# A change to a kernel

A Trainium2 kernel in raw Bass. Each change is traced through the code before it is run; then its result is given, and at the end why.

## The inputs

From the reference program:

~~~python
D_MODEL = 1024
BATCH = 1
SEQ = 256
DEPTH = 2
HEAD_DIM = 64
SB_HEADS = D_MODEL // 256
SB_WIDTH = SB_HEADS * HEAD_DIM
CV_WIDTH = D_MODEL // 4
CV_KERNEL = 31
DL_HEADS = D_MODEL // 128
DL_WIDTH = DL_HEADS * HEAD_DIM
MIX_WIDTH = SB_WIDTH + CV_WIDTH + DL_WIDTH
IN_WIDTH = 3 * SB_WIDTH + 2 * CV_WIDTH + 3 * DL_WIDTH
DL_PATTERN = ((128, 1), (512, 4), (2048, 16))
BLOCK = 128
ROPE_THETA = 10000.0
N_MEM = 256
X_HEADS = 4
X_HEAD_DIM = D_MODEL // X_HEADS
D_FF = 2816
FFN_KERNEL = 3
EPS = 1e-6
kernel_name = 'hybrid_stickbreak_conformer_dilated'
_drawn_inputs = setup_inputs
def setup_inputs(seed: int = 0) -> dict:
    key = jax.random.key(seed)
    ks = jax.random.split(key, 32)
    f32 = jnp.float32
    def dense(k, shape, fan_in):
        return jax.random.normal(k, shape, f32) * (fan_in ** -0.5)
    def gain(k, shape):
        return 1.0 + 0.02 * jax.random.normal(k, shape, f32)
    def bias(k, shape):
        return 0.02 * jax.random.normal(k, shape, f32)
    offset = jax.random.randint(ks[2], (BATCH, 1), 0, 1024, dtype=jnp.int32)
    positions = (offset + jnp.arange(SEQ, dtype=jnp.int32)[None, :]).astype(jnp.int32)
    return {
        'x': jax.random.normal(ks[0], (BATCH, SEQ, D_MODEL), f32),
        'mem': jax.random.normal(ks[1], (BATCH, N_MEM, D_MODEL), f32),
        'positions': positions,
        'mix_norm_pre': gain(ks[3], (DEPTH, D_MODEL)),
        'w_in': dense(ks[4], (DEPTH, D_MODEL, IN_WIDTH), D_MODEL),
        'cv_w': dense(ks[5], (DEPTH, CV_KERNEL, CV_WIDTH), CV_KERNEL),
        'cv_b': bias(ks[6], (DEPTH, CV_WIDTH)),
        'cv_ln_g': gain(ks[7], (DEPTH, CV_WIDTH)),
        'cv_ln_b': bias(ks[8], (DEPTH, CV_WIDTH)),
        'cv_pw_w': dense(ks[9], (DEPTH, CV_WIDTH, CV_WIDTH), CV_WIDTH),
        'cv_pw_b': bias(ks[10], (DEPTH, CV_WIDTH)),
        'w_out': dense(ks[11], (DEPTH, MIX_WIDTH, D_MODEL), MIX_WIDTH),
        'mix_norm_post': gain(ks[12], (DEPTH, D_MODEL)),
        'x_norm_pre': gain(ks[13], (DEPTH, D_MODEL)),
        'mem_norm': gain(ks[14], (DEPTH, D_MODEL)),
        'x_wq': dense(ks[15], (DEPTH, D_MODEL, D_MODEL), D_MODEL),
        'x_wk': dense(ks[16], (DEPTH, D_MODEL, D_MODEL), D_MODEL),
        'x_wv': dense(ks[17], (DEPTH, D_MODEL, D_MODEL), D_MODEL),
        'x_wo': dense(ks[18], (DEPTH, D_MODEL, D_MODEL), D_MODEL),
        'x_norm_post': gain(ks[19], (DEPTH, D_MODEL)),
        'ffn_norm_pre': gain(ks[20], (DEPTH, D_MODEL)),
        'ffn_w_up': dense(ks[21], (DEPTH, D_MODEL, 2 * D_FF), D_MODEL),
        'ffn_conv_w': dense(ks[22], (DEPTH, FFN_KERNEL, 2 * D_FF), FFN_KERNEL),
        'ffn_conv_b': bias(ks[23], (DEPTH, 2 * D_FF)),
        'ffn_w_down': dense(ks[24], (DEPTH, D_FF, D_MODEL), D_FF),
        'ffn_norm_post': gain(ks[25], (DEPTH, D_MODEL)),
    }
def setup_inputs(seed=0):
    import zlib
    import numpy as np
    out = dict(_drawn_inputs(seed))
    spreads = {}
    factors = {'cv_ln_g': 3.689,
     'cv_ln_b': 4.655,
     'mix_norm_post': 2.884,
     'x_norm_pre': 3.329,
     'x_norm_post': 3.29,
     'ffn_norm_pre': 2.988,
     'ffn_conv_b': 2.858,
     'ffn_norm_post': 4.114,
     'cv_pw_b': 2.975}
    for name, (base, spread) in spreads.items():
        noise = np.random.default_rng([zlib.crc32(name.encode()), seed]).standard_normal(out[name].shape)
        drawn = base * np.exp(spread * noise) if base else spread * noise
        out[name] = jnp.asarray(drawn.astype(out[name].dtype))
    for name, factor in factors.items():
        out[name] = (out[name] * factor).astype(out[name].dtype)
    return out
~~~

## The kernel

This version passes the check below. Parts that the changes do not touch are left out, as marked.

~~~python
from contextlib import ExitStack
import numpy as np
import concourse.bass as bass
from concourse import mybir
F32 = mybir.dt.float32
F32R = mybir.dt.float32r
BF16 = mybir.dt.bfloat16
I32 = mybir.dt.int32
ACT = mybir.ActivationFunctionType
ALU = mybir.AluOpType
AX_X = mybir.AxisListType.X
P = 128
DEPTH = 2
D = 1024
SEQ = 256
TOK = SEQ // P
KC = D // P
HD = 64
SB_W, CV_W, DL_W = 256, 256, 512
# ... lines 20 to 23 left out
X_HEADS = 4
EPS = 1e-6
NT = 512
HALF = HD // 2
UNITS = 2
GW = UNITS * NT
PER_TILE = KC // UNITS
# ... lines 31 to 33 left out
G_IN = G_WK0 + PER_TILE
G_DLQ, G_CV, G_DLK, G_DLV, G_SBQK, G_SBV = (G_IN + i * PER_TILE for i in range(6))
# ... lines 36 to 39 left out
G_XQ = G_WV1 + PER_TILE
G_XO = G_XQ + 2 * PER_TILE
G_UP = G_XO + 2 * PER_TILE
G_DOWN = G_UP + UP_TILES * PER_TILE
GROUPS = G_DOWN + 2 * DOWN_GROUPS
RING = 4
AHEAD = RING - 1
# ... lines 47 to 67 left out
AW = 3 * P
CC_ID = 0
CC_FRQ = CC_ID + P
CC_TRI = CC_FRQ + HALF
CC_ONE = CC_TRI + P
CC_SB = CC_ONE + P
CC_NEG = CC_SB + 2 * AW
CC_MUL = CC_NEG + AW
CC = CC_MUL + AW
MEM_G, MIX_PRE, MIX_POST, X_PRE, X_POST, FFN_PRE, FFN_POST = range(7)
class Chain:
    def __init__(self, engine, sem):
        self.engine, self.sem, self.n = engine, sem, 0
    def link(self, instruction):
        self.n += 1
        instruction.then_inc(self.sem, 1)
        self.engine.wait_ge(self.sem, self.n)
# ... lines 85 to 87 left out
    def __init__(self, sem, per_layer, before=0, unit=1):
        self.sem, self.per_layer, self.before, self.unit = sem, per_layer, before, unit
    def at(self, layer, n):
        return (layer * self.per_layer + (self.before + n)) * self.unit
def hybrid_trunk(nc, x, mem, pos, consts, gains, params, pw, stream, out):
    with ExitStack() as ctx:
        def sb(name, cols, dt=F32):
            return ctx.enter_context(nc.sbuf_tensor(name, [P, cols], dt))
        def signal(name, per_layer, before=0, unit=1):
            return Signal(ctx.enter_context(nc.semaphore(name)), per_layer, before, unit)
# ... lines 98 to 116 left out
        oT_hi = sb("oT_hi", KC * SEQ, F32R)
        oT_lo = sb("oT_lo", KC * SEQ, F32R)
# ... lines 119 to 127 left out
        V_hi = xT[:, 0:TOK * D]
# ... lines 129 to 132 left out
        cst = sb("cst", CC)
# ... lines 134 to 149 left out
        zs, sp, tt = (sb_a[:, i * 2 * AW:(i + 1) * 2 * AW] for i in range(3))
# ... lines 151 to 159 left out
        sbT = part(4 * SEQ).rearrange("p (c n) -> p c n", c=4)
# ... lines 161 to 185 left out
        acc2 = [ctx.enter_context(nc.psum_tensor(f"acc{s}", [P, TOK, NT], F32)) for s in range(2)]
        accs = [[a[:, t] for t in range(TOK)] for a in acc2]
        psA = ctx.enter_context(nc.psum_tensor("psAB", [P, 2, NT], F32))
        psAB = [psA[:, 0], psA[:, 1]]
        psC = ctx.enter_context(nc.psum_tensor("psCD", [P, 2, NT], F32))
        psCD = [psC[:, 0], psC[:, 1]]
# ... lines 192 to 197 left out
            return up_pair(j, n // 2)[:, n % 2]
# ... lines 199 to 204 stand in the diff
        gain_rows = arena[0:KC, 4 * D + NT + 3 * P:4 * D + NT + 4 * P]
# ... lines 206 to 211 stand in the diff
        tri = signs[:, 0:P]
        ones = signs[:, P:2 * P]
        sbmask = cst[:, CC_SB:CC_SB + 2 * AW]
        negm = cst[:, CC_NEG:CC_NEG + AW]
        mult = cst[:, CC_MUL:CC_MUL + AW]
# ... lines 217 to 219 left out
        w_used = signal("w_used", GROUPS, before=RING)
        mem0_in = signal("mem0_in", 0, before=1, unit=16)
        mem1_in = signal("mem1_in", 0, before=1, unit=16)
        head_in = signal("head_in", 0, before=1, unit=16)
# ... lines 224 to 231 left out
        gain0_cols = signal("gain0_cols", 0, before=1)
        diag_set = signal("diag_set", 0, before=TOK)
# ... lines 234 to 240 stand in the diff
        gpost_in = signal("gpost_in", 3, before=1, unit=16)
# ... lines 242 to 244 left out
        mem_sq = signal("mem_sq", 0, before=TOK)
# ... lines 246 to 254 left out
        h_sq = signal("h_sq", 3 * 2 * TOK)
# ... lines 256 to 258 left out
        xt_tr = signal("xt_tr", 3 * 2 * TOK)
        xt_hi = signal("xt_hi", 3 * 2 * TOK)
        xt_lo = signal("xt_lo", 3 * 2 * TOK)
# ... lines 262 to 286 left out
        sbT_in = signal("sbT_in", 2)
# ... lines 288 to 297 left out
        zs_ready = signal("zs_ready", 2)
# ... lines 299 to 326 left out
        xo_hi = signal("xo_hi", X_HEADS)
        xo_lo = signal("xo_lo", X_HEADS)
# ... lines 329 to 338 left out
        dve_chain = ctx.enter_context(nc.semaphore("dve_chain"))
        act_chain = ctx.enter_context(nc.semaphore("act_chain"))
        out_done = signal("out_done", 0, before=2 * TOK, unit=16)
        def st(i, n=1):
            return stat[:, i:i + n]
        S_HSQ, S_HMS, S_HRS, S_H0, S_YSQ, S_YMS, S_YRS, S_Y0, S_POW = 0, 4, 6, 8, 10, 14, 16, 18, 20
        S_MX, S_NB, S_DEN, S_RDEN = 24, 32, 40, 48
# ... lines 346 to 355 stand in the diff
            return v[:, 0:TOK * D].rearrange("p (m n) -> p m n", m=2)[:, :, hd * 2 * P:(hd + 1) * 2 * P]
# ... lines 357 to 389 left out
        def _(pool):
# ... lines 391 to 400 left out
            def before_sub_layer(l, i, t):
                pool.wait_ge(h_ms.sem, h_ms.at(l, TOK * i + t + 1))
                rsqrt(S_HRS + t, S_HMS + t).then_inc(h_rs.sem, 1)
            pool.dma_start(posi[:, :], pos).then_inc(pos_in.sem, 16)
            for l in range(DEPTH):
# ... lines 406 to 415 stand in the diff
            for l in range(DEPTH):
                def turn(i):
                    for t in range(TOK):
                        pool.wait_ge(y_ms.sem, y_ms.at(l, TOK * i + t + 1))
                        rsqrt(S_YRS + t, S_YMS + t).then_inc(y_rs.sem, 1)
                        if not ends(l, i):
                            before_sub_layer(l, i + 1, t)
                if l:
# ... lines 424 to 431 stand in the diff
                gain(gpre, gpre_in, l, X_PRE)
# ... lines 433 to 453 left out
        def _(act):
            own = Chain(act, act_chain)
            def memory_base(t):
                for b in range(2):
                    act.wait_ge(mt_tr.sem, 2 * t + b + 1)
                    act.activation(memn[:, t * D + b * NT:t * D + (b + 1) * NT], psCD[b], ACT.Copy).then_inc(mt_base.sem, 1)
            def memory_hi(l, t, n0=0):
                for b in range(2):
                    act.wait_ge(mt_scaled.sem, mt_scaled.at(l, n0 + 2 * t + b + 1))
                    act.activation(chunks(mT_hi, b, t), blocks(mem_scaled(t, b)), ACT.Copy).then_inc(mt_hi.sem, 1)
            def split_group(l, g):
                s = g % RING
                act.wait_ge(raw_in[s].sem, raw_in[s].at(l, g // RING + 1))
                act.wait_ge(w_used.sem, w_used.at(l, used_before(g)))
                act.activation(home(g)[0], raw[:, s * GW:(s + 1) * GW], ACT.Copy).then_inc(w_hi.sem, 1)
            def squares_h(l, i, t):
                for n in range(2):
                    cols = slice(t * D + n * NT, t * D + (n + 1) * NT)
# ... lines 472 to 507 stand in the diff
                    upto = min(upto, GROUPS * (DEPTH - l) - 1)
                    for g in range(split_to[0], upto + 1):
                        split_group(l, g)
                    split_to[0] = max(split_to[0], upto + 1)
# ... lines 512 to 514 left out
                def squares_first(bank_set, g_end):
                    act.wait_ge(w_used.sem, w_used.at(l, g_end))
# ... lines 517 to 558 left out
                def transposed_in(dst, src, g_end, arrived):
                    act.wait_ge(w_used.sem, w_used.at(l, g_end))
                    for b in range(2):
                        act.activation(dst[:, b * 2 * SEQ:(b + 1) * 2 * SEQ], src[b], ACT.Copy).then_inc(arrived.sem, 1)
# ... lines 563 to 601 left out
                def keep_hi(c):
                    act.wait_ge(sp_ready.sem, sp_ready.at(l, c + 1))
                    act.activation(sp_hi[:, :], sp, ACT.Copy).then_inc(sp_hi_in.sem, 1)
# ... lines 605 to 607 left out
                g_wk0, g_dlq, g_cv = first_groups(l)
                if l:
                    input_hi(0, 0)
                    split(6)
                    transposed_in(KT[:, 0:4 * SEQ], psAB, g_wk0 + PER_TILE, KT_in)
                    split(g_dlq + PER_TILE - 1)
                    input_hi(0, 1)
# ... lines 615 to 621 stand in the diff
                    memory_base(1)
                    split(g_cv + PER_TILE + 1)
                    memory_hi(0, 1, -2 * TOK)
                split(g_cv + PER_TILE - 1 + AHEAD)
# ... lines 626 to 628 left out
                act.wait_ge(w_used.sem, w_used.at(l, g_cv + PER_TILE))
                def columns(dst, ready, arrived):
                    for t in range(TOK):
                        act.wait_ge(ready.sem, ready.at(l, t + 1))
                        act.activation(dst[:, :, t * P:(t + 1) * P], blocks(psCD[t]), ACT.Copy).then_inc(arrived.sem, 1)
                if l:
                    act.activation(sig, accs[1][1][:, :], ACT.Sigmoid).then_inc(cv_sig.sem, 1)
# ... lines 636 to 657 left out
                for t in range(TOK):
                    if not l:
                        act.wait_ge(h_rs.sem, t + 1)
                    act.activation(dlv[:, t * NT:(t + 1) * NT], accs[1][t][:, :], ACT.Copy,
                                   scale=1.0 if l else st(S_HRS + t)).then_inc(dlv_in.sem, 1)
# ... lines 663 to 671 left out
                split(G_SBQK + 3 + AHEAD)
# ... lines 673 to 675 left out
                exp_pair(3)
# ... lines 677 to 684 stand in the diff
                split(G_SBV + 1 + AHEAD)
                keep_hi(0)
                act.wait_ge(w_used.sem, w_used.at(l, G_SBV + PER_TILE // 2))
                for t in range(TOK):
                    rows_t = slice(t * SB_W, (t + 1) * SB_W)
                    e = act.activation(sbv[:, rows_t], accs[1][0][:, rows_t], ACT.Copy, scale=1.0 if l else st(S_HRS + t))
# ... lines 691 to 735 left out
                def xp_columns(hd):
                    act.wait_ge(xp_tr.sem, xp_tr.at(l, hd + 1))
                    if hd:
                        act.wait_ge(xo_done.sem, xo_done.at(l, hd))
                    act.activation(xpT_hi[:, :], psCD[0][:, :], ACT.Copy).then_inc(xpT_in.sem, 1)
                def values_hi(hd):
                    act.wait_ge(V_in.sem, V_in.at(l, 2 * TOK))
                    act.wait_ge(w_used.sem, w_used.at(l, G_XQ + PER_TILE + 2))
# ... lines 744 to 750 stand in the diff
                    act.activation(mT_hi[:, cols], KT[:, cols], ACT.Copy).then_inc(k_hi.sem, 1)
# ... lines 752 to 754 left out
                for t in range(TOK):
                    act.wait_ge(rows_tr.sem, rows_tr.at(l, t + 1))
                    act.activation(by_chunk(qT_hi)[:, 0:4, t * P:(t + 1) * P], blocks(psCD[t]), ACT.Copy).then_inc(qT_in.sem, 1)
# ... lines 758 to 762 left out
                def queries_hi(b, done, n):
                    act.wait_ge(done.sem, done.at(l, n))
                    act.activation(qT_hi[:, (4 + 2 * b) * SEQ:(6 + 2 * b) * SEQ], accs[1][b][:, :],
                                   ACT.Copy).then_inc(qT_in.sem, 1)
                queries_hi(0, q_half, 1)
                xp_columns(0)
# ... lines 769 to 776 stand in the diff
                split(G_XO + AHEAD)
                split(G_XO + 2 + AHEAD)
                crossed_hi(2)
                xp_columns(3)
                split(G_XO + 4 + AHEAD)
# ... lines 782 to 843 left out
        def _(dve):
            own = Chain(dve, dve_chain)
            dve.memset(ones0, 1.0).then_inc(ones_set.sem, 1)
            tiny = lambda c: st(c, TOK)
            def split_group(l, g):
                s = g % RING
                cols = slice(s * GW, (s + 1) * GW)
                dve.wait_ge(w_hi.sem, w_hi.at(l, g + 1))
                hi, lo = home(g)
                dve.tensor_tensor(lo, raw[:, cols], hi.bitcast(F32), ALU.subtract).then_inc(w_lo.sem, 1)
# ... lines 854 to 883 left out
            def memory_scale(t):
                rows = slice(t * D, (t + 1) * D)
                dve.wait_ge(mem_rs.sem, mem_rs.at(0, t - TOK + 1))
                dve.tensor_scalar(xn[:, rows], memn[:, rows], st(S_MRS + t), None, ALU.mult).then_inc(mg_done.sem, 1)
            def memory_gain(l, t):
                for b in range(2):
                    dve.wait_ge(mt_base.sem, 2 * t + b + 1)
                    cols = mem_cols[:, l * KC + 4 * b:l * KC + 4 * b + 4].unsqueeze(2).to_broadcast([P, 4, P])
                    dve.tensor_tensor(blocks(mem_scaled(t, b)), blocks(memn[:, t * D + b * NT:t * D + (b + 1) * NT]), cols,
                                      ALU.mult).then_inc(mt_scaled.sem, 1)
# ... lines 894 to 898 left out
            def norm_input(l, i, t):
                dve.wait_ge(h_sq.sem, h_sq.at(l, 2 * TOK * i + 2 * t + 1))
                own.link(dve.tensor_scalar(st(S_H0 + t), st(S_HSQ + 2 * t), 1.0 / D, EPS, ALU.mult, ALU.add))
                dve.wait_ge(h_sq.sem, h_sq.at(l, 2 * TOK * i + 2 * (t + 1)))
                dve.scalar_tensor_tensor(st(S_HMS + t), st(S_HSQ + 2 * t + 1), 1.0 / D, st(S_H0 + t),
                                         ALU.mult, ALU.add).then_inc(h_ms.sem, 1)
            def norm_scale(l, i, t, n_gain):
                dve.wait_ge(gpre_in.sem, gpre_in.at(l, n_gain))
                dve.wait_ge(h_rs.sem, h_rs.at(l, TOK * i + t + 1))
                for n in range(2):
# ... lines 909 to 918 stand in the diff
            def roots_diagonal(t):
                dve.wait_ge(head_in.sem, 16)
                dve.wait_ge(h_rs.sem, t + 1)
                dve.tensor_scalar(diag[:, t * P:(t + 1) * P], ident, st(S_HRS + t), None,
                                  ALU.mult).then_inc(diag_set.sem, 1)
            def first_angles_scaled():
                dve.wait_ge(trig_ready.sem, 1)
                for t in range(TOK):
                    cols = slice(2 * t * HALF, 2 * (t + 1) * HALF)
                    own.link(dve.tensor_scalar(trig0[:, cols], trig[:, cols], st(S_HRS + t), None, ALU.mult))
# ... lines 929 to 944 stand in the diff
                    upto = min(upto, GROUPS * (DEPTH - l) - 1)
                    for g in range(split_to[0], upto + 1):
                        split_group(l, g)
                    split_to[0] = max(split_to[0], upto + 1)
                def input_lo(i, t):
                    for b in range(2):
                        dve.wait_ge(xt_hi.sem, xt_hi.at(l, 2 * TOK * i + 2 * t + b + 1))
                        dve.tensor_tensor(x_chunks(1, b, t), blocks(psCD[b]),
                                          x_chunks(0, b, t).bitcast(F32), ALU.subtract).then_inc(xt_lo.sem, 1)
# ... lines 954 to 1086 left out
                def conv_taps(lo, hi):
                    for j in range(lo, hi):
                        for c in range(2):
# ... lines 1090 to 1093 left out
                            else:
                                dve.wait_ge(own.sem, own.n - (0 if j == CV_K - 1 and c else 1))
                            e = dve.scalar_tensor_tensor(acc, src, w, acc, ALU.mult, ALU.add)
                            if j < CV_K - 1:
                                own.n += 1
                                e.then_inc(own.sem, 1)
                            else:
                                e.then_inc(conv_done.sem, 1)
# ... lines 1102 to 1109 stand in the diff
                def keep_lo(c):
                    dve.wait_ge(sp_hi_in.sem, sp_hi_in.at(l, c + 1))
                    dve.tensor_tensor(sp_lo[:, :], sp, sp_hi[:, :].bitcast(F32), ALU.subtract).then_inc(sp_lo_in.sem, 1)
                def sb_between(c):
# ... lines 1114 to 1116 left out
                    view = lambda a: a.rearrange("p (h n) -> p h n", h=2)
                    dve.tensor_tensor(view(tt), psA[:, :, 0:AW], view(zs), ALU.add).then_inc(t_ready.sem, 1)
                g_wk0, g_dlq, g_cv = first_groups(l)
# ... lines 1120 to 1127 left out
                else:
# ... lines 1129 to 1140 stand in the diff
                    split(g_cv + PER_TILE)
# ... lines 1142 to 1144 left out
                    dve.tensor_copy(root_row, psAB[1][:, 0:SEQ]).then_inc(root_row_in.sem, 1)
                    split(g_cv + PER_TILE + 1)
                    memory_lo(0, 1, -2 * TOK)
                    angles()
# ... lines 1149 to 1155 stand in the diff
                    dve.tensor_tensor(gated_rows, by_half(accs[1][0][:, :]), by_half(sig), ALU.mult).then_inc(gpad_in.sem, 1)
                else:
                    dve.wait_ge(root_row_in.sem, 1)
                    dve.wait_ge(w_used.sem, w_used.at(l, g_cv + PER_TILE))
                    dve.tensor_tensor(by_half(sig), by_half(accs[1][1][:, :]), by_token(2), ALU.mult).then_inc(gate_scaled.sem, 1)
                    own.link(dve.tensor_tensor(gated_rows, by_half(accs[1][0][:, :]), by_token(2), ALU.mult))
                    dve.wait_ge(cv_sig.sem, cv_sig.at(l, 1))
                    dve.tensor_tensor(gated_rows, gated_rows, by_half(sig), ALU.mult).then_inc(gpad_in.sem, 1)
# ... lines 1164 to 1201 left out
                split(G_SBQK + 2 + AHEAD)
# ... lines 1203 to 1205 left out
                scores_max(3)
# ... lines 1207 to 1212 stand in the diff
                split(G_SBV + AHEAD)
# ... lines 1214 to 1286 left out
                def values_lo(hd):
                    dve.wait_ge(v_hi.sem, v_hi.at(l, hd + 1))
                    dve.tensor_tensor(of_head(V_lo, hd), of_head(V, hd), of_head(V_hi, hd).bitcast(F32),
                                      ALU.subtract).then_inc(v_lo.sem, 1)
                def xp_lo(hd):
                    dve.wait_ge(xpT_in.sem, xpT_in.at(l, hd + 1))
                    dve.tensor_tensor(xpT_lo[:, :], psCD[0][:, :], xpT_hi[:, :].bitcast(F32),
                                      ALU.subtract).then_inc(xp_lo_in.sem, 1)
# ... lines 1295 to 1301 stand in the diff
                    queries_lo_rows(t)
# ... lines 1303 to 1310 left out
                xp_lo(0)
# ... lines 1312 to 1320 stand in the diff
                values_lo(2)
# ... lines 1322 to 1330 stand in the diff
                turn_to_up()
# ... lines 1332 to 1394 left out
        def _(pe):
            pe.nop().then_inc(w_used.sem, RING)
            pe.wait_ge(idle_set.sem, 1)
            def flip(dst, src, n=4):
                for i in range(n):
                    e = pe.transpose(dst[:, i * P:(i + 1) * P], src[:, i * P:(i + 1) * P], ident)
                return e
# ... lines 1402 to 1405 left out
            def first_memory(t):
                pe.wait_ge(mg_done.sem, mg_done.at(0, t - TOK + 1))
                for b in range(2):
                    if t:
                        pe.wait_ge(mt_base.sem, b + 1)
                    else:
                        pe.wait_ge(xt_lo.sem, 2 * TOK - 1 + b)
                    flip(psCD[b], xn[:, t * D + b * NT:t * D + (b + 1) * NT]).then_inc(mt_tr.sem, 1)
# ... lines 1414 to 1421 stand in the diff
                              start=True, stop=True)
            def spread_roots():
                pe.wait_ge(ones_set.sem, 1)
                for t in range(TOK):
# ... lines 1426 to 1438 stand in the diff
                    per = GW // width
                    for g in range(g0, g0 + groups):
# ... lines 1441 to 1452 left out
                        e.then_inc(w_used.sem, 1)
                def transposed_product(g0, groups, rhs, outs, k0=0, k_of=KC):
                    hi, lo, step = rhs
                    for g in range(g0, g0 + groups):
                        s = g % RING
                        pe.wait_ge(w_lo.sem, w_lo.at(l, g + 1))
                        for u in range(UNITS):
                            k = k0 + (g - g0) * UNITS + u
                            toks = slice(k * step, k * step + SEQ)
                            for c in range(4):
                                cols = slice(s * GW + u * NT + c * P, s * GW + u * NT + (c + 1) * P)
                                dst = feature_chunk(outs, c)[:, 0:SEQ]
# ... lines 1465 to 1580 left out
                def dl_values(c):
                    pe.wait_ge(pT_in.sem, pT_in.at(l, 2 * c + 2))
                    for r in range(2):
                        o, v0 = accs[1][1][r * HD:(r + 1) * HD, :], (2 * c + r) * HD
# ... lines 1585 to 1604 left out
                def sb_values(c, bank):
                    pe.wait_ge(a_ready.sem, a_ready.at(l, c + 1))
                    for r in range(2):
                        o, v0 = bank[r * HD:(r + 1) * HD, :], (2 * c + r) * HD
# ... lines 1609 to 1613 left out
                g_wk0, g_dlq, g_cv = first_groups(l)
# ... lines 1615 to 1621 left out
                else:
                    def first_pass(which, g, t):
                        hi_w, hi_x = which
# ... lines 1625 to 1630 stand in the diff
                            e = pe.matmul(acc[0][t], xT[:, 2 * k * SEQ + a0:2 * k * SEQ + a0 + P],
                                          w[:, g * GW + u * NT:g * GW + (u + 1) * NT],
                                          start=k == 0 and hi_w and hi_x, stop=k == KC - 1 and (not hi_x if t else not hi_w))
                        return e
                    both_hi, low_x, low_w = (True, True), (True, False), (False, True)
# ... lines 1636 to 1659 stand in the diff
                else:
                    transposed_product(g_cv, 1, X, acc[1])
                    memory_gains()
                    first_memory(0)
                    transposed_product(g_cv + 1, 1, X, acc[1], k0=2)
# ... lines 1665 to 1697 left out
                def stick_values(t):
                    for g in range(G_SBV, G_SBV + PER_TILE // 2):
                        if not t:
                            pe.wait_ge(w_lo.sem, w_lo.at(l, g + 1))
                        for u in range(2 * UNITS):
                            k = (g - G_SBV) * 2 * UNITS + u
                            cols = slice(g % RING * GW + u * SB_W, g % RING * GW + (u + 1) * SB_W)
                            dst = accs[1][0][:, t * SB_W:(t + 1) * SB_W]
# ... lines 1706 to 1769 left out
                def x_scores(hd):
                    if hd >= 2:
                        pe.wait_ge(xe_done.sem, xe_done.at(l, hd - 1))
                    for t in range(TOK):
                        for i in range(2):
                            dst, at = psAB[hd % 2][:, t * SEQ:(t + 1) * SEQ], (2 * hd + i) * SEQ
# ... lines 1776 to 1780 left out
                def x_flip(hd):
                    pe.wait_ge(xp_ready.sem, xp_ready.at(l, hd + 1))
                    for m in range(2):
                        for t in range(TOK):
                            e = pe.transpose(psCD[0][:, m * SEQ + t * P:m * SEQ + (t + 1) * P],
                                             xp[:, hd % 2, t, m * P:(m + 1) * P], ident)
# ... lines 1787 to 1797 stand in the diff
                            pe.matmul(dst, V_lo[:, v0:v0 + P], p_hi, start=False, stop=False)
                    pe.wait_ge(xp_lo_in.sem, xp_lo_in.at(l, hd + 1))
# ... lines 1800 to 1806 stand in the diff
                    pe.wait_ge(w_lo.sem, w_lo.at(l, g + 1))
                    for u in units:
                        k = KC - UNITS + u
                        x_hi, x_lo = (xT[:, (2 * k + part) * SEQ:(2 * k + part + 1) * SEQ] for part in range(2))
                        for c in range(2 * b, 2 * b + 2):
                            cols = slice(g % RING * GW + u * NT + c * P, g % RING * GW + u * NT + (c + 1) * P)
                            dst = feature_chunk(acc[1], c)[:, 0:SEQ]
# ... lines 1814 to 1828 left out
                last_queries(G_XQ + PER_TILE + 3, 1, range(1, UNITS)).then_inc(w_used.sem, 1)
# ... lines 1830 to 1836 left out
                def wo(hd, n, t):
                    at = wo_groups.index((hd, n))
                    if not t:
                        pe.wait_ge(w_lo.sem, w_lo.at(l, G_XO + at + 1))
                    e = one_tile(G_XO + at, O, acc[n][t], 2 * hd, t, hd == 0, hd == X_HEADS - 1)
                    if t:
# ... lines 1843 to 1860 stand in the diff
                wo(3, 0, 0)
# ... lines 1862 to 1867 left out
                def up(i, t):
# ... lines 1869 to 1872 left out
                    if k0 % 4 == 0:
                        pe.wait_ge(xt_lo.sem, xt_lo.at(l, 4 * TOK + 2 * t + k0 // 4 + 1))
# ... lines 1875 to 1955 left out
    before = np.concatenate([np.arange(SEQ)[None, :] > i, j > i], axis=1)
# ... lines 1957 to 1984 left out
~~~

## The check

Each version is built for the chip and then run in the instruction-level simulator with its race detector on. The run must end, and the outputs must be finite and agree with the reference within bounds. A version can fail by a data race, a semaphore race, a deadlock, NaN or inf, wrong values, a read of memory that it has not written, or a refusal by the build. The simulator fills memory that was never written with NaN and refuses most reads of bytes that still belong to an earlier tile.

## Change 1, to the kernel above

~~~diff
--- before.py
+++ after.py
@@ -199,6 +199,7 @@
         def up_pair(j, n):
             return ((psC, acc2[1]) if j % 2 == 0 else (psA, acc2[0]))[n]
         attended = accs[1][1][:, 0:SEQ]
+        crossed_bank = [psCD[1], accs[0][1][:, :]]
         y_banks = [[a[:, :] for a in accs[0]], [a[:, :] for a in accs[1]], psAB]
         ones0 = arena[:, 4 * D + NT:4 * D + NT + P]
         diag = arena[:, 4 * D + NT + P:4 * D + NT + 3 * P]
@@ -206,6 +207,7 @@
         root_row = gpre[:, 0:SEQ]
         trig0 = gpre[:, SEQ:SEQ + TOK * 2 * HALF]
         gain0 = gpre[:, SEQ + TOK * 2 * HALF:SEQ + TOK * 2 * HALF + KC]
+        first_bank = lambda t, b: (psAB if t else psCD)[b]
         by_token = lambda n: root_row.unsqueeze(1).to_broadcast([P, n, SEQ])
         mem_gains = gpost[0:DEPTH * KC, 0:P]
         ident = cst[:, CC_ID:CC_ID + P]
@@ -234,7 +236,7 @@
         root_spread = signal("root_spread", 0, before=1)
         root_row_in = signal("root_row_in", 0, before=1)
         gate_scaled = signal("gate_scaled", 0, before=1)
-        sbT_raw = signal("sbT_raw", 0, before=2)
+        x0_hi_rest = signal("x0_hi_rest", 0, before=1)
         gpre_in = signal("gpre_in", 3, unit=16)
         mem_gains_in = signal("mem_gains_in", 0, before=1, unit=16)
         mem_gains_tr = signal("mem_gains_tr", 0, before=1)
@@ -346,10 +348,13 @@
         S_BN, S_MV, S_LMS, S_LRS = 56, 68, 72, 74
         S_XMX, S_XNB, S_XDEN, S_XRD = 76, 80, 84, 88
         S_MMS, S_MRS = 92, 94
+        S_KRS = S_MMS
         def x_chunks(part, b, t):
             return xT_part(part)[:, 4 * b:4 * b + 4, t * P:(t + 1) * P]
         def chunks(buf, b, t):
             return buf[:, :].rearrange("p (c n) -> p c n", c=KC)[:, 4 * b:4 * b + 4, t * P:(t + 1) * P]
+        def by_half(a):
+            return a.rearrange("p (c n) -> p c n", c=2)
         def blocks(ps, n=4):
             return ps[:, 0:n * P].rearrange("p (c n) -> p c n", c=n)
         def of_head(v, hd):
@@ -406,10 +411,10 @@
                 pool.dma_start(mem_gains[l * KC:(l + 1) * KC, :],
                                gains[l, MEM_G, :].rearrange("(k n) -> k n", k=KC)).then_inc(mem_gains_in.sem, 16)
             for t in range(TOK):
-                before_sub_layer(0, 0, t)
-            for t in range(TOK):
                 pool.wait_ge(mem_ms.sem, mem_ms.at(0, t - TOK + 1))
                 rsqrt(S_MRS + t, S_MMS + t).then_inc(mem_rs.sem, 1)
+            for t in range(TOK):
+                before_sub_layer(0, 0, t)
             load_params(0)
             pool.wait_ge(mem_gains_tr.sem, 1)
             gain(gpost, gpost_in, 0, MIX_POST)
@@ -424,8 +429,6 @@
                     pool.wait_ge(xn_ready.sem, xn_ready.at(l, 2 * TOK))
                 else:
                     pool.wait_ge(root_row_in.sem, 1)
-                    pool.wait_ge(sbT_raw.sem, 2)
-                    pool.tensor_tensor(sbT, sbT, by_token(4), ALU.mult).then_inc(sbT_in.sem, 2)
                     pool.wait_ge(gpad_in.sem, 1)
                     pool.wait_ge(k_roped.sem, TOK)
                     pool.wait_ge(sbT_in.sem, 2)
@@ -472,36 +475,34 @@
                     act.wait_ge(h_ready.sem, h_ready.at(l, 2 * TOK * (i - 1) + 2 * t + n + 1))
                     act.activation(junk[:, cols], h[:, cols], ACT.Square, accum_out=st(S_HSQ + 2 * t + n)).then_inc(h_sq.sem, 1)
             def squares_x(t):
+                act.wait_ge(mem_sq.sem, mem_sq.at(0, t + 1 - TOK))
                 for n in range(2):
                     act.wait_ge((x1_in if t else x0_in[n]).sem, 16)
                     cols = slice(t * D + n * NT, t * D + (n + 1) * NT)
                     act.activation(junk[:, cols], h[:, cols], ACT.Square, accum_out=st(S_HSQ + 2 * t + n)).then_inc(h_sq.sem, 1)
             def squares_memory(t, landed):
-                act.wait_ge(h_sq.sem, h_sq.at(0, 2 * TOK))
                 act.wait_ge(landed.sem, 16)
                 act.activation(junk[:, t * D:(t + 1) * D], memn[:, t * D:(t + 1) * D], ACT.Square,
                                accum_out=st(S_YSQ + t)).then_inc(mem_sq.sem, 1)
-            def first_input_hi(t, b):
+            def first_input_hi(t, b, n=4):
                 act.wait_ge(gain0_cols.sem, 1)
                 act.wait_ge(xt_tr.sem, 2 * t + b + 1)
-                for c in range(4):
-                    e = act.activation(x_chunks(0, b, t)[:, c], blocks(psCD[b])[:, c], ACT.Copy,
+                for c in range(n):
+                    e = act.activation(x_chunks(0, b, t)[:, c], blocks(first_bank(t, b))[:, c], ACT.Copy,
                                        scale=gain0[:, 4 * b + c:4 * b + c + 1])
                 e.then_inc(xt_hi.sem, 1)
+            act.dma_start(cst[:, 0:CC_TRI], consts[:, 0:CC_TRI]).then_inc(head_in.sem, 16)
             act.dma_start(gain_rows, gains[0, MIX_PRE, :].rearrange("(k p) -> k p", p=P)).then_inc(gain0_in.sem, 16)
-            act.dma_start(cst[:, 0:CC_TRI], consts[:, 0:CC_TRI]).then_inc(head_in.sem, 16)
             act.wait_ge(half_set.sem, 1)
             own.link(act.activation(junk[:, 0:1], st(S_POW), ACT.Sin))
-            first_input_hi(0, 0)
+            first_input_hi(0, 0, 2)
             split_group(0, 0)
+            split_group(0, 1)
             first_input_hi(0, 1)
-            split_group(0, 1)
-            for b in range(2):
-                first_input_hi(1, b)
+            first_input_hi(1, 0)
             split_group(0, 2)
             split_group(0, 3)
-            squares_x(0)
-            squares_x(1)
+            first_input_hi(1, 1)
             for l in range(DEPTH):
                 split_to = [RING]
                 def split(upto):
@@ -615,7 +616,10 @@
                 else:
                     for t, landed in enumerate((mem0_in, mem1_in)):
                         squares_memory(t, landed)
-                    split(g_cv + PER_TILE - 1)
+                        split(g_cv + t)
+                    for t in range(TOK):
+                        squares_x(t)
+                        split(g_cv + 2 + t)
                     memory_base(0)
                     split(g_cv + PER_TILE)
                     memory_hi(0, 0, -2 * TOK)
@@ -677,8 +681,11 @@
                 split(G_SBV + AHEAD)
                 mixed_hi(5, o_done, 2, attended)
                 p_columns(2)
-                transposed_in(sbT.rearrange("p c n -> p (c n)"), [a[:, :] for a in accs[0]], G_SBQK + PER_TILE,
-                              sbT_in if l else sbT_raw)
+                if l:
+                    transposed_in(sbT.rearrange("p c n -> p (c n)"), [a[:, :] for a in accs[0]], G_SBQK + PER_TILE, sbT_in)
+                else:
+                    act.wait_ge(w_used.sem, w_used.at(l, G_SBQK + PER_TILE))
+                    act.activation(sbT[:, 2:4], by_half(accs[0][1][:, :]), ACT.Copy).then_inc(sbT_in.sem, 1)
                 scale_pair(3)
                 mixed_hi(6, o_done, 3, attended)
                 softplus_pair(0)
@@ -744,7 +751,8 @@
                     act.activation(of_head(V_hi, hd), of_head(V, hd), ACT.Copy).then_inc(v_hi.sem, 1)
                 def crossed_hi(hd):
                     act.wait_ge(xo_done.sem, xo_done.at(l, hd + 1))
-                    act.activation(oT_hi[:, hd * 2 * SEQ:(hd + 1) * 2 * SEQ], psCD[1][:, :], ACT.Copy).then_inc(xo_hi.sem, 1)
+                    act.activation(oT_hi[:, hd * 2 * SEQ:(hd + 1) * 2 * SEQ], crossed_bank[hd % 2],
+                                   ACT.Copy).then_inc(xo_hi.sem, 1)
                 for b in range(2):
                     split(G_XQ + PER_TILE + 2 * b)
                     cols = slice(b * 4 * SEQ, (b + 1) * 4 * SEQ)
@@ -769,8 +777,8 @@
                 queries_hi(1, w_used, G_XQ + 2 * PER_TILE)
                 split(G_XQ + 2 * PER_TILE - 1 + AHEAD)
                 exp_head(2)
+                xp_columns(1)
                 crossed_hi(0)
-                xp_columns(1)
                 exp_head(3)
                 crossed_hi(1)
                 xp_columns(2)
@@ -909,10 +917,17 @@
                     cols = slice(t * D + n * NT, t * D + (n + 1) * NT)
                     dve.scalar_tensor_tensor(xn[:, cols], h[:, cols], st(S_HRS + t),
                                              gpre[:, n * NT:(n + 1) * NT], ALU.mult, ALU.mult).then_inc(xn_ready.sem, 1)
+            def first_input_rest():
+                dve.wait_ge(xt_tr.sem, 1)
+                for c in range(2, 4):
+                    e = dve.tensor_scalar(x_chunks(0, 0, 0)[:, c], blocks(psCD[0])[:, c], gain0[:, c:c + 1], None,
+                                          ALU.mult)
+                e.then_inc(x0_hi_rest.sem, 1)
+                dve.wait_ge(x0_hi_rest.sem, 1)
             def first_input_lo(t, b):
                 dve.wait_ge(xt_hi.sem, 2 * t + b + 1)
                 for c in range(4):
-                    e = dve.scalar_tensor_tensor(x_chunks(1, b, t)[:, c], blocks(psCD[b])[:, c],
+                    e = dve.scalar_tensor_tensor(x_chunks(1, b, t)[:, c], blocks(first_bank(t, b))[:, c],
                                                  gain0[:, 4 * b + c:4 * b + c + 1],
                                                  x_chunks(0, b, t)[:, c].bitcast(F32), ALU.mult, ALU.subtract)
                 e.then_inc(xt_lo.sem, 1)
@@ -929,16 +944,15 @@
             dve.wait_ge(gain0_tr.sem, 1)
             dve.tensor_copy(gain0, psAB[0][:, 0:KC]).then_inc(gain0_cols.sem, 1)
             dve.wait_ge(gain0_cols.sem, 1)
+            first_input_rest()
             first_input_lo(0, 0)
             split_group(0, 0)
+            split_group(0, 1)
             first_input_lo(0, 1)
-            split_group(0, 1)
-            for b in range(2):
-                first_input_lo(1, b)
+            first_input_lo(1, 0)
             split_group(0, 2)
             split_group(0, 3)
-            for t in range(TOK):
-                norm_input(0, 0, t)
+            first_input_lo(1, 1)
             for l in range(DEPTH):
                 split_to = [RING]
                 def split(upto):
@@ -1102,8 +1116,13 @@
                 def sb_masked(c):
                     dve.wait_ge(z_done.sem, z_done.at(l, c + 1))
                     view = lambda a: a.rearrange("p (h n) -> p h n", h=2)
-                    dve.scalar_tensor_tensor(view(zs), psA[:, :, 0:AW], HD ** -0.5, view(sbmask),
-                                             ALU.mult, ALU.add).then_inc(zs_ready.sem, 1)
+                    if l:
+                        e = dve.scalar_tensor_tensor(view(zs), psA[:, :, 0:AW], HD ** -0.5, view(sbmask), ALU.mult, ALU.add)
+                    else:
+                        for t, (a, b) in enumerate(((0, SEQ), (SEQ, AW))):
+                            e = dve.scalar_tensor_tensor(view(zs)[:, :, a:b], psA[:, :, a:b], st(S_KRS + t),
+                                                         view(sbmask)[:, :, a:b], ALU.mult, ALU.add)
+                    e.then_inc(zs_ready.sem, 1)
                 def sb_keep(c):
                     dve.wait_ge(sp0_ready.sem, sp0_ready.at(l, c + 1))
                     dve.scalar_tensor_tensor(sp, zs, 0.0, sp, ALU.max, ALU.add).then_inc(sp_ready.sem, 1)
@@ -1129,12 +1148,14 @@
                     for t in range(TOK):
                         dve.wait_ge(mem_sq.sem, mem_sq.at(0, t + 1 - TOK))
                         mean_square(S_MMS + t, S_YSQ + t).then_inc(mem_ms.sem, 1)
-                    memory_scale(0)
-                    split(g_cv)
-                    memory_scale(1)
+                        split(g_cv + t)
+                        memory_scale(t)
+                    for t in range(TOK):
+                        norm_input(0, 0, t)
+                        split(g_cv + 2 + t)
                     for t in range(TOK):
                         roots_diagonal(t)
-                    split(g_cv + PER_TILE - 1)
+                    own.link(dve.tensor_scalar(st(S_KRS, TOK), st(S_HRS, TOK), HD ** -0.5, None, ALU.mult))
                     dve.wait_ge(mem_gains_tr.sem, 1)
                     own.link(dve.tensor_copy(mem_cols[:, :], psAB[0][:, 0:DEPTH * KC]))
                     memory_gain(0, 0)
@@ -1149,7 +1170,6 @@
                     dve.memset(gpad[:, :, 0:CV_K - 1], 0.0).then_inc(gpad_zero.sem, 1)
                     dve.wait_ge(par_in.sem, par_in.at(l, 0))
                 split(g_cv + PER_TILE - 1 + AHEAD)
-                by_half = lambda a: a.rearrange("p (c n) -> p c n", c=2)
                 gated_rows = gpad[:, :, CV_K - 1:CV_K - 1 + SEQ]
                 if l:
                     dve.wait_ge(cv_sig.sem, cv_sig.at(l, 1))
@@ -1207,6 +1227,9 @@
                 split(G_SBQK + 3 + AHEAD)
                 conv_taps(16, 17)
                 mixed_lo(2, 5, attended)
+                if not l:
+                    dve.wait_ge(w_used.sem, w_used.at(l, G_SBQK + PER_TILE))
+                    dve.tensor_tensor(sbT[:, 0:2], by_half(accs[0][0][:, :]), by_token(2), ALU.mult).then_inc(sbT_in.sem, 1)
                 probabilities(3)
                 conv_taps(17, 19)
                 sb_masked(0)
@@ -1295,7 +1318,7 @@
                 def crossed_lo(hd):
                     dve.wait_ge(xo_hi.sem, xo_hi.at(l, hd + 1))
                     cols = slice(hd * 2 * SEQ, (hd + 1) * 2 * SEQ)
-                    dve.tensor_tensor(oT_lo[:, cols], psCD[1][:, :], oT_hi[:, cols].bitcast(F32),
+                    dve.tensor_tensor(oT_lo[:, cols], crossed_bank[hd % 2], oT_hi[:, cols].bitcast(F32),
                                       ALU.subtract).then_inc(xo_lo.sem, 1)
                 split(G_XQ + PER_TILE + 1 + AHEAD)
                 for t in range(TOK):
@@ -1312,9 +1335,9 @@
                 cross_max(2)
                 queries_lo(1)
                 cross_norm(2)
-                crossed_lo(0)
                 xp_lo(1)
                 cross_max(3)
+                crossed_lo(0)
                 split(G_XQ + 2 * PER_TILE - 1 + AHEAD)
                 cross_norm(3)
                 crossed_lo(1)
@@ -1322,9 +1345,10 @@
                 xp_lo(2)
                 split(G_XO + AHEAD)
                 values_lo(3)
-                split(G_XO + 2 + AHEAD)
+                split(G_XO + 1 + AHEAD)
                 crossed_lo(2)
                 xp_lo(3)
+                split(G_XO + 2 + AHEAD)
                 split(G_XO + 4 + AHEAD)
                 crossed_lo(3)
                 dve.wait_ge(gpost_in.sem, gpost_in.at(l, 1))
@@ -1414,8 +1438,8 @@
             def first_input(t, b):
                 pe.wait_ge((x1_in if t else x0_in[b]).sem, 16)
                 if t:
-                    pe.wait_ge(xt_lo.sem, b + 1)
-                flip(psCD[b], h[:, t * D + b * NT:t * D + (b + 1) * NT]).then_inc(xt_tr.sem, 1)
+                    pe.wait_ge(gain0_cols.sem, 1)
+                flip(first_bank(t, b), h[:, t * D + b * NT:t * D + (b + 1) * NT]).then_inc(xt_tr.sem, 1)
             def idle_products(n):
                 for i in range(n):
                     pe.matmul(accs[1][0][:, :], idle[:, :], idle[:, :].unsqueeze(1).to_broadcast([P, NT // P, P]),
@@ -1426,13 +1450,12 @@
                     pe.wait_ge(diag_set.sem, t + 1)
                     e = pe.matmul(psAB[1][:, t * P:(t + 1) * P], ones0, diag[:, t * P:(t + 1) * P], start=True, stop=True)
                 e.then_inc(root_spread.sem, 1)
-            idle_products(7)
+            idle_products(6)
             pe.wait_ge(head_in.sem, 16)
             pe.wait_ge(gain0_in.sem, 16)
             pe.matmul(psAB[0][:, 0:KC], gain_rows, ident[0:KC, 0:KC], start=True, stop=True).then_inc(gain0_tr.sem, 1)
             first_input(0, 0)
-            idle_products(5)
-            first_input(0, 1)
+            idle_products(4)
             for l in range(DEPTH):
                 def product(g0, groups, lhs, outs, k0=0, k_of=KC, width=NT, order=None):
                     hi, lo, step = lhs
@@ -1625,6 +1648,8 @@
                         if not t:
                             pe.wait_ge((w_hi if hi_w else w_lo).sem, g + 1)
                         pe.wait_ge((xt_hi if hi_x else xt_lo).sem, 2 * t + g // 2 + 1)
+                        if g == 1 and not t:
+                            pe.wait_ge(x0_hi_rest.sem, 1)
                         w, a0 = (whi if hi_w else wlo), (0 if hi_x else SEQ) + t * P
                         for u in range(UNITS):
                             k = g * UNITS + u
@@ -1636,24 +1661,30 @@
                     first_pass(both_hi, 0, 0)
                     first_pass(low_x, 0, 0)
                     first_pass(low_w, 0, 0)
+                    first_input(0, 1)
                     first_pass(both_hi, 1, 0)
                     first_pass(low_x, 1, 0)
+                    first_input(1, 0)
+                    first_input(1, 1)
                     first_pass(low_w, 1, 0)
-                    for b in range(2):
-                        first_input(1, b)
+                    first_pass(both_hi, 0, 1)
+                    first_pass(both_hi, 1, 1)
+                    first_pass(low_w, 0, 1)
+                    first_pass(low_w, 1, 1)
+                    first_pass(low_x, 0, 1).then_inc(w_used.sem, 1)
+                    first_pass(low_x, 1, 1).then_inc(w_used.sem, 1)
                     first_pass(both_hi, 2, 0)
                     first_pass(low_x, 2, 0)
-                    first_pass(both_hi, 0, 1)
-                    first_pass(both_hi, 1, 1)
-                    first_pass(low_w, 2, 0)
                     first_pass(both_hi, 3, 0)
                     first_pass(low_x, 3, 0)
+                    first_pass(low_w, 2, 0)
+                    first_pass(low_w, 3, 0)
                     first_pass(both_hi, 2, 1)
-                    first_pass(low_w, 3, 0)
                     first_pass(both_hi, 3, 1)
-                    for g in range(PER_TILE):
-                        first_pass(low_w, g, 1)
-                        first_pass(low_x, g, 1).then_inc(w_used.sem, 1)
+                    first_pass(low_w, 2, 1)
+                    first_pass(low_w, 3, 1)
+                    first_pass(low_x, 2, 1).then_inc(w_used.sem, 1)
+                    first_pass(low_x, 3, 1).then_inc(w_used.sem, 1)
                 if l:
                     transposed_product(g_cv, PER_TILE, X, acc[1])
                     rows_to_columns(qr, q_roped, 0, q_tr)
@@ -1787,11 +1818,11 @@
                     e.then_inc(xp_tr.sem, 1)
                 def x_values(hd):
                     pe.wait_ge(xpT_in.sem, xpT_in.at(l, hd + 1))
-                    if hd:
-                        pe.wait_ge(xo_lo.sem, xo_lo.at(l, hd))
+                    if hd >= 2:
+                        pe.wait_ge(xo_lo.sem, xo_lo.at(l, hd - 1))
                     pe.wait_ge(v_lo.sem, v_lo.at(l, hd + 1))
                     for i in range(2):
-                        dst = psCD[1][:, i * SEQ:(i + 1) * SEQ]
+                        dst = crossed_bank[hd % 2][:, i * SEQ:(i + 1) * SEQ]
                         for m in range(2):
                             v0, p_hi = m * D + (2 * hd + i) * P, xpT_hi[:, m * SEQ:(m + 1) * SEQ]
                             pe.matmul(dst, V_hi[:, v0:v0 + P], p_hi, start=i == 0 and m == 0, stop=False)
@@ -1800,7 +1831,7 @@
                     for i in range(2):
                         for m in range(2):
                             v0 = m * D + (2 * hd + i) * P
-                            e = pe.matmul(psCD[1][:, i * SEQ:(i + 1) * SEQ], V_hi[:, v0:v0 + P],
+                            e = pe.matmul(crossed_bank[hd % 2][:, i * SEQ:(i + 1) * SEQ], V_hi[:, v0:v0 + P],
                                           xpT_lo[:, m * SEQ:(m + 1) * SEQ], start=False, stop=i == 1 and m == 1)
                     e.then_inc(xo_done.sem, 1)
                 def last_queries(g, b, units):
@@ -1843,18 +1874,18 @@
                         e.then_inc(w_used.sem, 1)
                     elif hd == X_HEADS - 1:
                         e.then_inc(y_tile0.sem, 1)
+                x_values(1)
+                x_flip(2)
                 pe.wait_ge(xo_lo.sem, xo_lo.at(l, 1))
                 wo(0, 0, 0)
-                x_values(1)
-                x_flip(2)
                 wo(0, 1, 0)
+                x_values(2)
+                x_flip(3)
                 pe.wait_ge(xo_lo.sem, xo_lo.at(l, 2))
                 wo(1, 0, 0)
-                x_values(2)
-                x_flip(3)
                 wo(1, 1, 0)
+                x_values(3)
                 pe.wait_ge(xo_lo.sem, xo_lo.at(l, 3))
-                x_values(3)
                 wo(2, 0, 0)
                 wo(2, 1, 0)
                 pe.wait_ge(xo_lo.sem, xo_lo.at(l, X_HEADS))
~~~

### Trace

1. The hunks, in order.
- `crossed_bank` alternates `psCD[1]` and `accs[0][1]`. `first_bank` gives `psCD` for t = 0 and `psAB` for t = 1.
- Semaphore `sbT_raw` is replaced by `x0_hi_rest`. `S_KRS` aliases stat columns 92 and 93 (`S_MMS`). `by_half` is hoisted.
- Pool: the memory `rsqrt` now precedes `before_sub_layer(0, 0, t)`. The `sbT` scaling and its wait are removed.
- ScalarE: `squares_x` waits on `mem_sq`, `squares_memory` loses its `h_sq` wait, `first_input_hi(0, 0, 2)` writes two chunks, two DMAs swap, the prologue is reordered and the squares move into layer 0.
- ScalarE: layer 0 copies only `sbT[:, 2:4]`. `crossed_hi` reads `crossed_bank`. `xp_columns(1)` precedes `crossed_hi(0)`.
- VectorE: `first_input_rest` is added, `norm_input` moves, `sb_masked` uses `S_KRS`, `S_KRS` is written, `sbT[:, 0:2]` is scaled, and `crossed_lo` and two splits move.
- TensorE: `first_input` waits on `gain0_cols` for t = 1, there are fewer idle products, the first pass is reordered with an `x0_hi_rest` wait, `x_values` alternates banks and waits on `xo_lo` at `hd - 1`, and the `wo` calls are reordered.

2. Bank `psCD[0]` at the start. TensorE runs `first_input(0, 0)`: `flip(first_bank(t, b), ...).then_inc(xt_tr.sem, 1)` fills `psCD[0]`, and `xt_tr` becomes 1. `psC` is `[P, 2, NT]` fp32, so `psCD[0]` is 512 × 4 = 2048 bytes per partition, one bank, on all 128 partitions.
ScalarE in `first_input_hi(0, 0, 2)` waits `gain0_cols >= 1` and `xt_tr >= 1`, then reads `blocks(psCD[0])[:, c]` for c = 0, 1 (columns 0 to 255).
VectorE waits `gain0_cols >= 1`, enters `first_input_rest`, waits `xt_tr >= 1` and reads `blocks(psCD[0])[:, c]` for c = 2, 3 (columns 256 to 511).
Does anything order these two readers? VectorE's wait on `xt_hi` sits in `first_input_lo(0, 0)`, after `first_input_rest`. ScalarE never waits on `x0_hi_rest`; only VectorE and TensorE do. Both engines are released by the same two increments.
The Trainium skill, "PSUM — Partial Sum Buffer", states that two different engines on one bank and quadrant raise a collision error, a ScalarE read against a VectorE read included, even at disjoint columns. Before the change VectorE reached this bank only after `xt_hi`. This is an unordered pair of accesses to one PSUM bank, a bank conflict.

3. `psAB` as the t = 1 bank. `psAB[0][:, 0:KC]` holds the gain until VectorE's `tensor_copy(gain0, ...)` increments `gain0_cols`, and `first_input(1, b)` waits on it. ScalarE reads after `xt_tr >= 3, 4`, and VectorE after `xt_hi >= 3, 4`. Later writers (`memory_gains`, `spread_roots`) follow `first_pass(low_x, 3, 1)`, which waits `xt_lo >= 2 + 1 + 1 = 4`. These accesses form a chain.

4. Chunks 2 and 3 of the high part for t = 0. `first_pass(both_hi, 1, 0)` reads k = 2, 3 and waits on `x0_hi_rest`. `first_input_lo(0, 0)` reads them after `dve.wait_ge(x0_hi_rest.sem, 1)`. Group 0 needs k = 0, 1, covered by `xt_hi >= 1`. The `gain0` scalar has the `gain0_cols` wait ahead of it. No gap here.

5. Prologue progress. ScalarE runs hi(0,0), splits 0 and 1, hi(0,1) needing `xt_tr` 2, hi(1,0) needing 3, splits 2 and 3, hi(1,1) needing 4. TensorE issues `first_input(0, 1)` after `low_w` of group 0, which needs `w_lo` 1 from VectorE's `split_group(0, 0)`, available. The t = 1 flips follow `low_x` of group 1, needing `w_hi` 2 and `xt_lo` 1. `low_x(0, 1)` needs `xt_lo` 3 from lo(1,0), before VectorE's splits 2 and 3. The first matmul issued into each accumulator is `both_hi` at k = 0, and the last is `low_w(3, 0)` or `low_x(3, 1)` at k = 7, matching `start` and `stop`. `w_used` still gains four increments in group order. No cycle appears.

6. The squares. `squares_x(t)` overwrites `junk` columns written by `squares_memory(t)` and waits `mem_sq.at(0, t - 1)` = t + 1, which closes that overlap. ScalarE calls `split(g_cv + t)` between them, VectorE mirrors this, and `memory_scale(0)` comes before `split(g_cv + 1)`. TensorE's `first_memory(0)` needs `mg_done` 1 after group `g_cv` only. The pool order (memory roots, then `h_rs`) agrees with VectorE's order. `used_before` is left out.

7. `S_KRS` over `S_MMS`. The pool reads `S_MMS + t` and increments `mem_rs`; VectorE waited on `mem_rs` for both t in `memory_scale` before writing columns 92 and 93. `S_HRS` is read after `h_rs >= 2` in `roots_diagonal(1)`. `own.link` orders the write before `sb_masked`. The ranges (0, 256) and (256, 384) tile `AW` = 384. The line building `before` pairs 256 query columns with one key tile and 128 with the other, consistent with a per-partition key scale; the score matmuls are left out.

8. `sbT` in layer 0. ScalarE reads `accs[0][1]` and VectorE reads `accs[0][0]`, different banks, each after `w_used` at `G_SBQK + PER_TILE`. Each adds 1 to `sbT_in`, total 2, equal to `per_layer`. The pool waits for 2 before replacing `gpre`, which holds `root_row`. A wait for 1 alone would be ambiguous between two engines; TensorE's wait on `sbT_in` is left out, and the pool earlier added 2 at once.

9. `crossed_bank`. hd 0 and 2 use `psCD[1]`, hd 1 and 3 use `accs[0][1]`. `x_values(2)` waits `xo_lo` 1 and `x_values(3)` waits `xo_lo` 2, each the previous reader of its bank. `crossed_lo` waits on `xo_hi`, so the two readers are in sequence. `acc[0][1]` is written by `wo(hd, 0, 1)`, and every printed `wo` before `pe.wait_ge(xo_lo.sem, xo_lo.at(l, X_HEADS))` has t = 0. The last reader of `accs[0][1]` before `x_values(1)` is left out.

10. Progress in the `wo` region. `x_values(1)` needs `xp_lo(1)`, now ahead of `crossed_lo(0)`. `xp_columns(2)` waits `xo_done` 2, which follows TensorE's `xp_lo_in` wait. `wo(0, 0, 0)`, `wo(0, 1, 0)` and `wo(1, 0, 0)` need early `G_XO` groups, supplied by the splits at `G_XO + AHEAD` and `G_XO + 1 + AHEAD`; `wo_groups` and `home` are left out. The printed waits show no loop.

11. Weighing. Step 2 found a ScalarE read and a VectorE read of bank `psCD[0]` with no semaphore between them on any schedule, at the very start of the kernel, ahead of every place left open in steps 6, 8, 9 and 10. The doubt is whether the race detector counts two reads at disjoint columns as a bank conflict; the Trainium skill does not say what the simulator does, though it lists the pairing as a hardware error. The forecast is a failure by PSUM bank conflict, with a pass as the next most likely result.

Verdict before the run: it fails with a data race (chance of passing: 36 in 100).

### Result

The version failed with a data race.

~~~text
PsumBankConflict: PSUM bank conflict (core 0): Activation READ(psCD) and the earlier DVE READ(psCD) both use PSUM bank 6, partitions 0-31, and nothing orders them: the earlier instruction is DVE instruction #4 and engine Activation is only synchronized with DVE instructions through #2.
Prior Instruction I-2375 : DVE TensorScalarPtr out=[dt.float32r@xT_set+1536:[[4096, 128], [1, 128]]] in=[dt.float32@psCD_set+384:[[1024, 128], [1, 128]], dt.float32@gpre_set+387:[[1024, 128], [1, 1]]] op0=AluOpType.mult reverse0=False op1=AluOpType.bypass reverse1=False apply_transpose=False is_tensor_scalar_addr=False is_scalar_tensor_tensor=False is_tensor_tensor_scan=False negate_second_output=False  update:S[x0_hi_rest]++1
Current Instruction I-693 : ACT Activation wait:S[xt_tr]>=1 out=[dt.float32r@xT_set:[[4096, 128], [1, 128]]] in=[dt.float32@psCD_set:[[1024, 128], [1, 128]], 0, dt.float32@gpre_set+384:[[1024, 128], [1, 1]], 0] func=ActivationFunctionType.Copy 
~~~

## Trying a fix

Step 2 found this. The message's current Activation (I-693) reads columns 0-127 of psCD; the earlier DVE instruction #4 (I-2375) read from column 384, same bank 6. Activation knows DVE only through #2. The repair here orders both readers; xt_hi already marks ScalarE's last read.

~~~diff
--- before.py
+++ after.py
@@ -919,5 +919,5 @@
                                              gpre[:, n * NT:(n + 1) * NT], ALU.mult, ALU.mult).then_inc(xn_ready.sem, 1)
             def first_input_rest():
-                dve.wait_ge(xt_tr.sem, 1)
+                dve.wait_ge(xt_hi.sem, 1)
                 for c in range(2, 4):
                     e = dve.tensor_scalar(x_chunks(0, 0, 0)[:, c], blocks(psCD[0])[:, c], gain0[:, c:c + 1], None,
~~~

VectorE now reads psCD[0] only after ScalarE's two chunks have completed, and through that wait after the flips too. ScalarE's count needs nothing from first_input_rest, so no cycle arises, and TensorE still waits on x0_hi_rest for chunks 2 and 3. Hidden faults remain possible where lines are left out: junk against xn during the moved squares, waits on sbT_in, and the last reader of accs[0][1]. Chance of passing: 77 in 100.

The patched version passed the check.

The pass confirms that an order between the two readers removes the reported conflict; the patched version was not run on a chip. The patch cures the fault: `first_input_rest` starts after ScalarE's two chunks. It gives up the overlap of the two engines' reads of `psCD[0]`, while VectorE still writes chunks 2 and 3 of the high part for t = 0. A ScalarE wait on `x0_hi_rest` ahead of its reads would order them the other way.

## Why change 1 failed

The rule is in the Trainium skill, "PSUM — Partial Sum Buffer": two engines on one bank and quadrant collide, reads at disjoint columns included. Before the change VectorE first reached the bank in `first_input_lo(0, 0)`, whose `xt_hi` wait put it behind ScalarE. By the same page a chip would be harmed whenever the reads overlap, with mostly wrong read data and status 1004, though near the edge of the overlap the data can be wrong without the error (not run on a chip).

The trace in hindsight. Step 2 decided it. Step 10 is loose about the splits: `split(G_XQ + 2 * PER_TILE - 1 + AHEAD)` already covers groups up to `G_XO + 2`, so the two splits it names add only groups `G_XO + 3` and `G_XO + 4`. The result settles the doubt of step 11: the race detector counts two reads at disjoint columns of one bank as a conflict. The patched version changes none of the places left open in steps 6, 8, 9 and 10, which rested on left-out lines, so they pass the check; step 7 also leaned on unprinted score matmuls.

To carry over. When a change splits the evacuation of one PSUM bank between ScalarE and VectorE in raw Bass, check that the two readers use different banks or quadrants, or that a semaphore orders them; disjoint columns do not suffice.
